# A change to a kernel

A Trainium2 kernel in Tile for eight cores. Each change is traced through the code before it is run; then its result is given, and at the end why.

## The inputs

From the reference program:

~~~python
D_MODEL = 1024
BATCH = 1
SEQ = 512
DEPTH = 1
MLA_HEADS = 8
MLA_NOPE_DIM = 64
MLA_ROPE_DIM = 32
MLA_V_DIM = 64
MLA_Q_RANK = 256
MLA_KV_RANK = 128
MOBA_HEADS = 8
MOBA_HEAD_DIM = 64
MOBA_BLOCK = 256
MOBA_TOPK = 3
MOBA_Q_CHUNK = 32
D_FF = 4 * D_MODEL
ROPE_THETA = 10000.0
NORM_EPS = 1e-6
Q_BLOCK = 128
NEG_INF = -1e30
MLA_WIDTH = MLA_HEADS * MLA_V_DIM
MOBA_WIDTH = MOBA_HEADS * MOBA_HEAD_DIM
MIX_WIDTH = MLA_WIDTH + MOBA_WIDTH
IN_COLS = MLA_Q_RANK + MLA_KV_RANK + MLA_ROPE_DIM + 3 * MOBA_WIDTH
kernel_name = 'hymba_mla_moba_sandwich_layer'
_drawn_inputs = setup_float32
def setup_float32(seed: int = 0) -> dict:
    key = jax.random.key(0)
    ks = jax.random.split(key, 14)
    def nrm(k, shape, scale):
        return jax.random.normal(k, shape, jnp.float32) * scale
    def gain(k, n):
        return 1.0 + 0.05 * jax.random.normal(k, (DEPTH, n), jnp.float32)
    return {
        'x': nrm(ks[0], (BATCH, SEQ, D_MODEL), 1.0),
        'attn_pre_g': gain(ks[1], D_MODEL),
        'w_in': nrm(ks[2], (DEPTH, D_MODEL, IN_COLS), D_MODEL ** -0.5),
        'mla_q_norm_g': gain(ks[3], MLA_Q_RANK),
        'w_mla_q_up': nrm(ks[4], (DEPTH, MLA_Q_RANK, MLA_HEADS * (MLA_NOPE_DIM + MLA_ROPE_DIM)), MLA_Q_RANK ** -0.5),
        'mla_kv_norm_g': gain(ks[5], MLA_KV_RANK),
        'w_mla_kv_up': nrm(ks[6], (DEPTH, MLA_KV_RANK, MLA_HEADS * (MLA_NOPE_DIM + MLA_V_DIM)), MLA_KV_RANK ** -0.5),
        'w_out': nrm(ks[7], (DEPTH, MIX_WIDTH, D_MODEL), MIX_WIDTH ** -0.5),
        'attn_post_g': gain(ks[8], D_MODEL),
        'mlp_pre_g': gain(ks[9], D_MODEL),
        'w_up': nrm(ks[10], (DEPTH, D_MODEL, D_FF), D_MODEL ** -0.5),
        'w_down': nrm(ks[11], (DEPTH, D_FF, D_MODEL), D_FF ** -0.5),
        'mlp_post_g': gain(ks[12], D_MODEL),
    }
def setup_float32(seed=0):
    import zlib
    import numpy as np
    out = dict(_drawn_inputs(seed))
    spreads = {}
    factors = {}
    for name, (base, spread) in spreads.items():
        noise = np.random.default_rng([zlib.crc32(name.encode()), seed]).standard_normal(out[name].shape)
        drawn = base * np.exp(spread * noise) if base else spread * noise
        out[name] = __import__('jax').numpy.asarray(drawn.astype(out[name].dtype))
    for name, factor in factors.items():
        out[name] = (out[name] * factor).astype(out[name].dtype)
    return out
def setup_inputs():
    return {k: jnp.asarray(v).astype(jnp.bfloat16) for k, v in setup_float32(0).items()}
~~~

## The kernel

This version passes the check below.

~~~python
import math
import ml_dtypes
import numpy as np
import concourse.bass as bass
from concourse import mybir
BF = mybir.dt.bfloat16
F32 = mybir.dt.float32
ACT = mybir.ActivationFunctionType
ALU = mybir.AluOpType
AX = mybir.AxisListType
GROUPS = [list(range(8))]
EPS = 1e-6
S, D = 512, 1024
def input_shard_spec():
    eight = ("core_a", "core_b", "hbm")
    return {
        "x": (None, eight, None),
        "w_mla_q_up": (None, None, eight),
        "w_mla_kv_up": (None, None, eight),
        "w_up": (None, None, eight),
        "w_down": (None, eight, None),
    }
def _tables():
    bf = ml_dtypes.bfloat16
    pos = np.arange(S, dtype=np.float32)
    def angles(half):
        inv = (1.0 / (np.float32(10000.0) ** (np.arange(half, dtype=np.float32) / np.float32(half)))).astype(np.float32)
        return pos[:, None] * inv[None, :]
    a64 = angles(32)
    a32 = angles(16)
    cs = np.concatenate([np.cos(a64).T, np.sin(a64).T], axis=1)
    tabm = np.concatenate([np.cos(a32)[:, np.arange(32) % 16].T, np.sin(a32)[:, np.arange(32) % 16].T], axis=0)
    tabm = tabm.reshape(64, 8, 2, 32).transpose(0, 2, 1, 3).reshape(64, 512).astype(bf)
    sel = np.zeros((128, 64), np.float32)
    for k in range(128):
        for e in range(2):
            sel[k, 32 * e + 16 * e + k % 16] = 1.0
    pa = np.arange(128)
    pair = ((pa[:, None] % 32 == pa[None, :] % 32) / 1024.0).astype(np.float32)
    tabs = np.concatenate([sel, pair], axis=1).astype(bf)
    kr = np.zeros((8, 64, 64), np.float32)
    for r in range(8):
        for t in range(64):
            tok = 64 * r + t
            c, s = np.cos(a32[tok]), np.sin(a32[tok])
            kr[r, t] = np.concatenate([c, c, -s, s])
    return cs.astype(bf), tabs, tabm, kr
def kernel(tc, ins, outs):
    nc = tc.nc
    PE, DVE, SC, GP, SP = nc.tensor, nc.vector, nc.scalar, nc.gpsimd, nc.sync
    ET = mybir.EngineType
    out = outs[0][0]
    names = ("cs", "tabs", "tabm", "kr")
    cs_d, tabs_d, tabm_d, kr_d = (
        nc.inline_tensor(a, name="t_" + n) for n, a in zip(names, _tables())
    )
    def low():
        return nc.allow_low_precision(reason="sums of 256 squares, accumulated in fp32, rounded once as matmul operands")
    def after(inst, earlier):
        tc.add_manual_dep(
            inst.ins,
            earlier.ins.name,
            mybir.DependencyInfo(mybir.DependencyClass.Sync, mybir.DependencyReason.DATA),
            reason="keep the DMA engines free for the exchange",
        )
    with tc.sbuf_pool(name="sb", bufs=1) as sb, tc.psum_pool(name="ps", bufs=7) as ps, tc.psum_pool(
        name="pw", bufs=1
    ) as pw:
        def T(name, shape, dt=BF):
            return sb.tile(shape, dt, name=name)
        def bank(dt=F32):
            return ps.tile([128, 1024 if dt == BF else 512], dt, name="bank", tag="bank")
        uTo = T("uTo", [128, 8, 64])
        uTg = [T(f"uTg{i}", [128, 4, 512]) for i in range(2)]
        cTo = T("cTo", [128, 4, 64])
        cTg = [T("cTg0", [128, 8, 2, 64]), T("cTg1", [128, 512])]
        kT = [T(f"kT{h}", [128, 512]) for h in range(2)]
        mixT = [T(f"mixT{e}", [128, 8, 32]) for e in range(2)]
        mixR = [T(f"mixR{e}", [128, 8, 32]) for e in range(2)]
        u2To = T("u2To", [128, 2, 2, 4, 32])
        u2Tg = [T(f"u2Tg{i}", [128, 8, (2, 2, 4, 4, 4)[i], 32]) for i in range(5)]
        yP = [T(f"yP{i}", [128, 1024]) for i in range(4)]
        yR = [T(f"yR{i}", [128, 1024]) for i in range(4)]
        oB = [T(f"oB{i}", [128, 256]) for i in range(3)]
        oG = [T(f"oG{i}", [(32, 16, 16)[i], 8, 1024]) for i in range(3)]
        shared = [uTg[0], uTg[1], *cTg, kT[0], *mixR, *u2Tg, *yR, *oG]
        wt = T("wt", [128, 512])
        def spare(dt=F32):
            return pw.tile([128, 1024 if dt == BF else 512], dt, name="spare", tag="spare")
        def warm(n, cols=512):
            wps = spare()
            for _ in range(n):
                PE.matmul(wps[:, 0:cols], wt[:, 0:128], wt[:, 0:cols], start=True, stop=True)
        with (
            tc.collective(replica_groups=GROUPS, shared_outs=[t[:] for t in shared], sems=30) as cc,
            tc.manual_schedule(engines={ET.PE, ET.SP, ET.Pool}),
        ):
            sems = iter(cc.sems)
            def exchange(dst, src, **pattern):
                sem = next(sems)
                inc = cc.remote_dma_broadcast_einops(dst, src, remote_sem=sem, **pattern)
                trigger = cc.last_trigger
                cc.wait_inc(sem, inc, acquire=[dst])
                return trigger
            DVE.memset(wt[:], 0.0)
            xn = T("xn", [64, 1024])
            SP.dma_start(out=xn[:], in_=ins["x"][0])
            w_in = ins["w_in"][0].rearrange("(k p) c -> p k c", p=128)
            wlat = T("wlat", [128, 8, 416])
            SC.dma_start(out=wlat[:, 0:4], in_=w_in[:, 0:4, 0:416])
            g8 = T("g8", [8, 128])
            SP.dma_start(out=g8[:], in_=ins["attn_pre_g"][0].rearrange("(k p) -> k p", p=128))
            SP.dma_start(out=wlat[:, 4:8], in_=w_in[:, 4:8, 0:416])
            SC.preload_act_table_set("natural_log_exp_and_others")
            ones = T("ones", [128, 128])
            DVE.memset(ones[:], 1.0)
            zeros = T("zeros", [128, 256])
            DVE.memset(zeros[:], 0.0)
            def select(dst, src, pattern, base, step, op, fill):
                GP.affine_select(
                    out=dst, in_=src, pattern=pattern, compare_op=op, fill=fill, base=base, channel_multiplier=step
                )
            ident_t = T("ident", [128, 128])
            ident = ident_t[:]
            select(ident, ones[:], [[-1, 128]], 0, 1, ALU.is_equal, 0.0)
            pid_gp = GP.partition_id()
            krt = T("krt", [64, 64], F32)
            GP.dma_start(out=krt[:], in_=kr_d[bass.ds(pid_gp, 1), :, :])
            rot_t = T("rot", [128, 128])
            rotm = rot_t[:]
            rot4 = rotm.rearrange("p (b h i) -> p b h i", b=2, h=2)
            zero4 = zeros[:, 0:128].rearrange("p (b h i) -> p b h i", b=2, h=2)
            select(rot4[:, :, 0], zero4[:, :, 0], [[-64, 2], [-1, 32]], -32, 1, ALU.not_equal, -1.0)
            select(rot4[:, :, 1], zero4[:, :, 1], [[-64, 2], [-1, 32]], 0, 1, ALU.not_equal, 1.0)
            pid = SP.partition_id()
            gl = T("gl", [4, 128])
            DVE.memset(gl[:], 1.0)
            cs = T("cs", [32, 1024])
            SP.dma_start(out=cs[:], in_=cs_d[:, :])
            wqk = T("wqk", [128, 8, 128])
            wv = T("wv", [128, 8, 64])
            SP.dma_start(out=wqk[:, :, 0:64], in_=w_in[:, :, bass.ds(pid * 64 + 416, 64)])
            SP.dma_start(out=wqk[:, :, 64:128], in_=w_in[:, :, bass.ds(pid * 64 + 928, 64)])
            SP.dma_start(out=gl[0:2, :], in_=ins["mla_q_norm_g"][0].rearrange("(k p) -> k p", p=128))
            SP.dma_start(out=gl[2:3, :], in_=ins["mla_kv_norm_g"][0].rearrange("(k p) -> k p", p=128))
            epst = T("epst", [128, 1], F32)
            DVE.memset(epst[:], EPS)
            lat = T("lat", [64, 512])
            DVE.memset(lat[:, 384:448], 0.0)
            qT = [T(f"qT{h}", [128, 512]) for h in range(2)]
            va = [T(f"va{h}", [128, 4, 65]) for h in range(2)]
            scale = [96.0**-0.5, 64.0**-0.5]
            junk = T("junk", [128, 512], F32)
            junk2 = T("junk2", [64, 512], F32)
            four = T("four", [32, 128])
            DVE.tensor_copy(
                four[:].rearrange("p (r c) -> p r c", r=4), ident[0:32, 0:32].unsqueeze(1).broadcast_to([32, 4, 32])
            )
            warm(8)
            def rsq(name, ms, lo=0, hi=128, power=-0.5, bias=None):
                ln = sb.tile([128, 1], F32, name=f"ln_{name}")
                SC.activation(ln[lo:hi], ms, ACT.Ln, bias=epst[lo:hi] if bias is None else bias)
                r = sb.tile([128, 1], F32, name=f"r_{name}")
                SC.activation(r[lo:hi], ln[lo:hi], ACT.Exp, scale=power)
                return r
            with tc.high_priority():
                ss0 = T("ss0", [64, 3], F32)
                SC.activation(junk[0:64, :], xn[:, 0:512], ACT.Square, scale=1.0 / 32.0, accum_out=ss0[:, 0:1])
                DVE.scalar_tensor_tensor(
                    junk2[:], xn[:, 512:1024], 1.0 / 1024.0, xn[:, 512:1024], ALU.mult, ALU.mult, accum_out=ss0[:, 1:2]
                )
                DVE.tensor_scalar(ss0[:, 2:3], ss0[:, 1:2], EPS, None, ALU.add)
                r0 = rsq("0", ss0[:, 0:1], 0, 64, bias=ss0[:, 2:3])
                diag = T("diag", [64, 64])
                DVE.tensor_scalar(diag[:], ident[0:64, 0:64], r0[0:64], None, ALU.mult)
            gps0 = bank(BF)
            PE.transpose(gps0[:, 0:8], g8[:], ident[0:8, 0:8])
            gT0 = T("gT0", [128, 8], F32)
            DVE.tensor_copy(gT0[:], gps0[:, 0:8])
            for i in range(2):
                tp = bank()
                for k in range(4):
                    PE.matmul(
                        tp[:, 64 * k : 64 * k + 64], xn[:, 512 * i + 128 * k : 512 * i + 128 * k + 128], diag[:], start=True, stop=True
                    )
                sent_u = DVE.tensor_tensor(
                    uTo[:, 4 * i : 4 * i + 4],
                    tp[:, 0:256].rearrange("p (k t) -> p k t", k=4),
                    gT0[:, 4 * i : 4 * i + 4].unsqueeze(2).broadcast_to([128, 4, 64]),
                    ALU.mult,
                )
                exchange(
                    uTg[i][:].rearrange("p k (r t) -> p k r t", r=8), uTo[:, 4 * i : 4 * i + 4], repeat="R p k t -> S p k R t"
                )
            mask = [T(f"mask{e}", [128, 256]) for e in range(2)]
            def make_mask(e):
                for r in range(4):
                    p = slice(32 * r, 32 * r + 32)
                    select(mask[e][p, :], zeros[p, :], [[-1, 256]], 64 * r + 32 * e, 1, ALU.is_ge, -1e30)
            make_mask(0)
            GP.memset(kT[1][64:65, :], 0.0)
            GP.memset(qT[1][64:65, :], 0.0)
            for h in range(2):
                GP.memset(va[h][:, :, 64:65], 1.0)
            wqu = T("wqu", [128, 2, 128])
            first = SP.dma_start(out=wqu[:, :, 0:96], in_=ins["w_mla_q_up"][0].rearrange("(k p) c -> p k c", p=128))
            after(first, sent_u)
            wkvu = T("wkvu", [128, 128])
            SP.dma_start(out=wkvu[:], in_=ins["w_mla_kv_up"][0])
            tabs = T("tabs", [128, 192])
            SP.dma_start(out=wv[:, 0:3], in_=w_in[:, 0:3, bass.ds(pid * 64 + 1440, 64)])
            sel = [tabs[:, 0:32], tabs[:, 32:64]]
            pair = tabs[:, 64:192]
            lps, lps2 = bank(), bank()
            for i in range(2):
                for k in range(4 * i, 4 * i + 4):
                    PE.matmul(lps[0:64, 0:256], uTo[:, k, :], wlat[:, k, 0:256], start=k == 0, stop=k == 7)
                for k in range(4 * i, 4 * i + 4):
                    PE.matmul(lps2[0:64, 0:160], uTo[:, k, :], wlat[:, k, 256:416], start=k == 0, stop=k == 7)
            cps = [bank(), bank()]
            for i in range(2):
                PE.matmul(
                    cps[i][:],
                    four[:],
                    cs[:, 512 * i : 512 * i + 512],
                    start=True,
                    stop=True,
                )
            ssl = T("ssl", [64, 2], F32)
            lnl = T("lnl", [64, 2], F32)
            rl = T("rl", [64, 2], F32)
            krr = T("krr", [64, 64], F32)
            cosq, sinq = T("cosq", [128, 512]), T("sinq", [128, 512])
            with tc.high_priority():
                SC.activation(junk[0:64, 0:256], lps[0:64, 0:256], ACT.Square, scale=1.0 / 16.0, accum_out=ssl[:, 0:1])
                SC.activation(
                    junk[0:64, 256:384], lps2[0:64, 0:128], ACT.Square, scale=128.0**-0.5, accum_out=ssl[:, 1:2]
                )
                SC.activation(lnl[:], ssl[:], ACT.Ln, bias=epst[0:64])
                SC.activation(rl[:], lnl[:], ACT.Exp, scale=-0.5)
                DVE.tensor_tensor(krr[:, 0:32], lps2[0:64, 128:160], krt[:, 0:32], ALU.mult)
                DVE.tensor_tensor(krr[:, 32:48], lps2[0:64, 144:160], krt[:, 32:48], ALU.mult)
                DVE.tensor_tensor(krr[:, 48:64], lps2[0:64, 128:144], krt[:, 48:64], ALU.mult)
                DVE.tensor_tensor(lat[:, 448:480], krr[:, 0:32], krr[:, 32:64], ALU.add)
                DVE.tensor_copy(lat[:, 480:512], lat[:, 448:480])
                DVE.tensor_scalar(lat[:, 0:256], lps[0:64, 0:256], rl[:, 0:1], None, ALU.mult)
                scaled = SC.activation(lat[:, 256:384], lps2[0:64, 0:128], ACT.Copy, scale=rl[:, 1:2])
            after(SC.activation(cosq[:], cps[0][:], ACT.Copy), scaled)
            after(SC.activation(sinq[:], cps[1][:], ACT.Copy), scaled)
            qps = bank()
            def project_qk(lo, hi):
                for k in range(lo, hi):
                    PE.matmul(qps[:], wqk[:, k, :], uTg[k // 4][:, k % 4, :], start=k == 0, stop=k == 7)
            project_qk(0, 1)
            gps1 = bank(BF)
            PE.transpose(gps1[:, 0:4], gl[:], ident[0:4, 0:4])
            gTl = T("gTl", [128, 4], F32)
            DVE.tensor_copy(gTl[:], gps1[:, 0:4])
            ltp = bank(BF)
            for j in range(4):
                PE.transpose(ltp[:, 64 * j : 64 * j + 64], lat[:, 128 * j : 128 * j + 128], ident[0:64, 0:64])
            for js in ((0, 1), (2, 3)):
                with tc.high_priority():
                    sent_c = DVE.tensor_tensor(
                        cTo[:, js[0] : js[1] + 1],
                        ltp[:, 64 * js[0] : 64 * js[1] + 64].rearrange("p (j t) -> p j t", j=2),
                        gTl[:, js[0] : js[1] + 1].unsqueeze(2).broadcast_to([128, 2, 64]),
                        ALU.mult,
                    )
            exchange(cTg[0][:], cTo[:, 0:2], repeat="R p k t -> S p R k t")
            exchange(cTg[1][:].rearrange("p (r t) -> p r t", r=8), cTo[:, 2], repeat="R p t -> S p R t")
            exchange(kT[0][64:128, :].rearrange("p (r t) -> p r t", r=8), cTo[64:128, 3], repeat="R p t -> S p R t")
            project_qk(1, 8)
            qraw = T("qraw", [128, 512])
            t1 = T("t1", [128, 512])
            t2 = T("t2", [128, 512])
            tabm = T("tabm", [128, 512])
            after(SP.dma_start(out=tabm[64:128, :], in_=tabm_d[:, :]), sent_c)
            SP.dma_start(out=wv[:, 3:8], in_=w_in[:, 3:8, bass.ds(pid * 64 + 1440, 64)])
            SP.dma_start(out=tabs[:], in_=tabs_d[:, :])
            g_rows = T("g_rows", [128, 768])
            wo = T("wo", [128, 8, 1024])
            xo = T("xo", [128, 2, 256])
            wo_d = ins["w_out"][0].rearrange("(t r p) d -> t p r d", t=2, p=64)
            def load_wo(i):
                for t in range(2):
                    SP.dma_start(out=wo[64 * t : 64 * t + 64, 4 * i : 4 * i + 4], in_=wo_d[t, :, 4 * i : 4 * i + 4])
            def load_gain(i, name):
                SP.dma_start(
                    out=g_rows[:, 256 * i : 256 * i + 256],
                    in_=ins[name][0].rearrange("(c f) -> c f", c=4).unsqueeze(1).broadcast_to([4, 32, 256]),
                )
            load_wo(0)
            load_gain(0, "attn_post_g")
            load_gain(1, "mlp_pre_g")
            load_wo(1)
            for c in range(4):
                SP.dma_start(
                    out=xo[32 * c : 32 * c + 32], in_=ins["x"][0].rearrange("(e t) (c f) -> c t e f", e=2, c=4)[c]
                )
            wup = T("wup", [128, 8, 512])
            wdn = T("wdn", [128, 4, 1024])
            wup_d = ins["w_up"][0].rearrange("(k p) c -> p k c", p=128)
            wdn_d = ins["w_down"][0].rearrange("(k p) c -> p k c", p=128)
            after(GP.tensor_scalar(wqu[:, :, 96:112], wqu[:, :, 80:96], -1.0, None, ALU.mult), sent_c)
            after(GP.tensor_copy(wqu[:, :, 112:128], wqu[:, :, 64:80]), sent_c)
            class Head:
                def __init__(self, h):
                    self.h = h
                    self.rows = (128, 65)[h]
                    self.nm = T(f"nm{h}", [128, 4], F32)
                    self.rec = T(f"rec{h}", [128, 4], F32)
                    self.p = {(e, g): T(f"p{h}{e}{g}", [128, 256 * (g + 1)]) for e in range(2) for g in range(2)}
                    self.pT = [T(f"pT{h}{e}", [128, 6, 128]) for e in range(2)]
                    self.s, self.sT, self.o = {}, {}, {}
                    self.dm = T(f"dm{h}", [128, 2, 128])
                    for g in range(2):
                        GP.memset(self.p[0, g][:, 256 * g + 224 : 256 * g + 256], 0.0)
                @staticmethod
                def keys(e, g):
                    return 256 * g + 224 + 32 * e
                def scores(self, e, g):
                    h, n_, b, n = self.h, self.rows, bank(), self.keys(e, g)
                    q = slice(256 * e + 128 * g, 256 * e + 128 * g + 128)
                    PE.matmul(b[:, 0:n], qT[h][0:n_, q], kT[h][0:n_, 0:n], start=True, stop=False)
                    PE.matmul(b[:, 256 * g : n], ident, mask[e][:, 0 : n - 256 * g], start=False, stop=True)
                    self.s[e, g] = b[:, 0:n]
                def maximum(self, e, g):
                    i = 2 * e + g
                    DVE.tensor_reduce(self.nm[:, i : i + 1], self.s[e, g], AX.X, ALU.max, negate=True)
                def probs(self, e, g):
                    i = 2 * e + g
                    SC.activation(
                        self.p[e, g][:, 0 : self.keys(e, g)], self.s[e, g], ACT.Exp, bias=self.nm[:, i : i + 1]
                    )
                def scoresT(self, g):
                    h, n_ = self.h, self.rows
                    b = self.sT[g] = bank()[:, 0 : 256 * (g + 1)].rearrange("p (k q) -> p k q", q=128)
                    for k in range(2 * g + 2):
                        PE.matmul(
                            b[:, k],
                            kT[h][0:n_, 128 * k : 128 * k + 128],
                            qT[h][0:n_, 128 * g : 128 * g + 128],
                            start=k == 0,
                            stop=False,
                        )
                    for k in range(2):
                        PE.matmul(b[:, 2 * g + k], mask[0][:, 128 * k : 128 * k + 128], ident, start=False, stop=False)
                def diagonal(self, g):
                    DVE.tensor_scalar(self.dm[:, g], ident, self.nm[:, g : g + 1], None, ALU.mult)
                def probsT(self, g):
                    n = 2 * g + 2
                    PE.matmul(
                        self.sT[g], ones[:], self.dm[:, g].unsqueeze(1).broadcast_to([128, n, 128]), start=False, stop=True
                    )
                    SC.activation(self.pT[0][:, 2 * g : 2 * g + n], self.sT[g], ACT.Exp)
                def transpose(self, e):
                    b = bank(BF)[:, 0:768].rearrange("p (j q) -> p j q", q=128)
                    for j in range(6):
                        g, k = (0, j) if j < 2 else (1, j - 2)
                        PE.transpose(b[:, j], self.p[e, g][:, 128 * k : 128 * k + 128], ident)
                    return self.pT[e][:], b
                def values(self, e):
                    b = bank()
                    for j in range(6):
                        g, k = (0, j) if j < 2 else (1, j - 2)
                        PE.matmul(
                            b[:, 65 * g : 65 * g + 65],
                            self.pT[e][:, j],
                            va[self.h][:, k, :],
                            start=k == 0,
                            stop=k == 2 * g + 1,
                        )
                    self.o[e] = b[:, 0:130].rearrange("p (g d) -> p g d", d=65)
                def reciprocal(self, e):
                    DVE.reciprocal(self.rec[:, 2 * e : 2 * e + 2].unsqueeze(2), self.o[e][:, :, 64:65])
                def normalise(self, e):
                    h = self.h
                    DVE.tensor_tensor(
                        on[e][:, :, 64 * h : 64 * h + 64],
                        self.o[e][:, :, 0:64],
                        self.rec[:, 2 * e : 2 * e + 2].unsqueeze(2).broadcast_to([128, 2, 64]),
                        ALU.mult,
                    )
            on = [T(f"on{e}", [128, 2, 128]) for e in range(2)]
            def mix(e):
                b = bank(BF)
                for g in range(2):
                    PE.transpose(b[:, 128 * g : 128 * g + 128], on[e][:, g, :], ident)
                return mixT[e][:], b[:, 0:256].rearrange("p (s t) -> p s t", t=32)
            def halves(t):
                return t.rearrange("p (e r i) -> p e r i", e=2, r=8)
            def cores(t):
                return t.rearrange("p (r e i) -> p e r i", e=2, r=8)
            def evac(pair):
                return SC.activation(*pair, ACT.Copy)
            moba, mla = Head(1), Head(0)
            gg = T("gg", [128, 256])
            xg = T("xg", [128, 2, 256])
            def project_v(ks):
                for k in ks:
                    for r in range(4):
                        PE.matmul(
                            vps[:, 64 * r : 64 * r + 64],
                            uTg[k // 4][:, k % 4, 128 * r : 128 * r + 128],
                            wv[:, k, :],
                            start=k == r == 0,
                            stop=k == 7 and r == 3,
                        )
            ss1 = T("ss1", [128, 2])
            ss2 = T("ss2", [128, 2])
            r2 = T("r2", [128, 2], F32)
            tg, tp1, ty = T("tg", [128, 2, 256], F32), T("tp1", [128, 2, 256], F32), {}
            h1 = T("h1", [128, 2, 256], F32)
            h1c = T("h1c", [128, 2, 256])
            def project_out(e):
                ty[e] = yps = bank()
                for r in range(8):
                    for c in range(4):
                        PE.matmul(
                            yps[32 * c : 32 * c + 32, 0:256],
                            mixR[e][:, r, :],
                            wo[:, r, 256 * c : 256 * c + 256],
                            start=r == 0,
                            stop=r == 7,
                            tile_position=(0, 32 * c),
                        )
            def post_out(e):
                yps = ty[e]
                with low():
                    SC.activation(junk[:, 0:256], yps[:, 0:256], ACT.Square, accum_out=ss1[:, e : e + 1])
                with tc.high_priority():
                    DVE.tensor_tensor(tg[:, e], yps[:, 0:256], gg[:], ALU.mult)
            r1 = {}
            def norm(e):
                mps = bank()
                PE.matmul(mps[:, 0:1], pair, ss1[:, e : e + 1], start=True, stop=True)
                r1[e] = rsq(f"1{e}", mps[:, 0:1])
            def h1_scaled(e):
                r = r1[e]
                for j in range(2):
                    c = slice(128 * j, 128 * j + 128)
                    DVE.scalar_tensor_tensor(h1c[:, e, c], tg[:, e, c], r[:], xg[:, e, c], ALU.mult, ALU.add)
            sent = {}
            def h1_transposed(e):
                for j in range(2):
                    c = slice(128 * j, 128 * j + 128)
                    tp = (bank if j else spare)(BF)
                    PE.transpose(tp[:, 0:128], h1c[:, e, c], ident)
                    src = tp[:, 0:128].rearrange("p (c t) -> p c t", c=4)
                    if j == 0:
                        sent[e] = SC.activation(u2To[:, e, j], src, ACT.Copy)
                    else:
                        DVE.tensor_copy(u2To[:, e, j], src)
                    if e == j == 0:
                        for i in range(2):
                            exchange(u2Tg[i][:], u2To[:, e, j, 2 * i : 2 * i + 2], repeat="R p c t -> S p R c t")
                    else:
                        exchange(u2Tg[2 * e + j + 1][:], u2To[:, e, j], repeat="R p c t -> S p R c t")
            def residual(e):
                after(DVE.tensor_tensor(tp1[:, e], ty[e][:, 0:256], g_rows[:, 0:256], ALU.mult), sent[e])
                DVE.scalar_tensor_tensor(h1[:, e], tp1[:, e], r1[e][:], xo[:, e], ALU.mult, ALU.add)
                with low():
                    SC.activation(junk[:, 0:256], h1[:, e], ACT.Square, accum_out=ss2[:, e : e + 1])
            with tc.manual_schedule(engines={ET.DVE, ET.Activation}):
                SC.activation(qraw[:], qps[:], ACT.Copy)
                DVE.tensor_tensor(t1[:], qraw[:], cosq[:], ALU.mult)
                GP.tensor_tensor(t2[:, 256:512], qraw[:, 256:512], sinq[:, 256:512], ALU.mult)
                make_mask(1)
                DVE.tensor_tensor(t2[:, 0:256], qraw[:, 0:256], sinq[:, 0:256], ALU.mult)
                mq, mk, mv, rps, vps = bank(), bank(), bank(), bank(), bank()
                for k in range(2):
                    PE.matmul(mq[:], wqu[:, k, :], cTg[0][:, :, k, :], start=k == 0, stop=k == 1)
                PE.matmul(mk[0:64, :], wkvu[:, 0:64], cTg[1][:], start=True, stop=True)
                def copy_q(h, e, src):
                    rows = src.shape[0]
                    SC.activation(halves(qT[h][0:rows, :])[:, e], cores(src)[:, e], ACT.Copy, scale=scale[h])
                copy_q(0, 0, mq[:])
                SC.activation(kT[0][0:64, :], mk[0:64, :], ACT.Copy)
                copy_q(0, 1, mq[:])
                def rope_q(e):
                    c = slice(256 * e, 256 * e + 256)
                    DVE.tensor_tensor(qT[0][64:128, c], qT[0][64:128, c], tabm[64:128, c], ALU.mult)
                rope_q(0)
                for r in range(4):
                    PE.matmul(
                        mv[:, 64 * r : 64 * r + 64],
                        cTg[1][:, 128 * r : 128 * r + 128],
                        wkvu[:, 64:128],
                        start=r == 0,
                        stop=r == 3,
                    )
                DVE.tensor_copy(va[0][:, :, 0:64], mv[:, 0:256].rearrange("p (q d) -> p q d", q=4))
                project_v(range(2))
                PE.matmul(rps[:], ident, t1[:], start=True, stop=False)
                PE.matmul(rps[:], rotm, t2[:], start=False, stop=True)
                mla.scores(0, 0)
                mla.scores(0, 1)
                copy_q(1, 0, rps[0:64, :])
                SC.activation(kT[1][0:64, :], rps[64:128, :], ACT.Copy)
                for g in range(2):
                    mla.maximum(0, g)
                    mla.probs(0, g)
                rope_q(1)
                project_v(range(2, 7))
                moba.scores(0, 0)
                moba.scores(0, 1)
                copy_q(1, 1, rps[0:64, :])
                project_v(range(7, 8))
                SC.activation(va[1][:, :, 0:64], vps[:, 0:256].rearrange("p (q d) -> p q d", q=4), ACT.Copy)
                moba.scoresT(0)
                moba.scoresT(1)
                for g in range(2):
                    moba.maximum(0, g)
                for g in range(2):
                    moba.diagonal(g)
                DVE.tensor_copy(*mla.transpose(0))
                for g in range(2):
                    moba.probsT(g)
                mla.scores(1, 0)
                mla.maximum(1, 0)
                mla.probs(1, 0)
                mla.values(0)
                mla.reciprocal(0)
                mla.normalise(0)
                moba.values(0)
                moba.reciprocal(0)
                moba.normalise(0)
                mla.scores(1, 1)
                mla.maximum(1, 1)
                GP.tensor_tensor(gg[:], g_rows[:, 0:256], g_rows[:, 256:512], ALU.mult)
                sent_m = evac(mix(0))
                exchange(mixR[0][:], mixT[0][:], rearrange="R p S t -> S p R t")
                for e in range(2):
                    GP.tensor_tensor(xg[:, e], xo[:, e], g_rows[:, 256:512], ALU.mult)
                after(SP.dma_start(out=wup[:, 0:2], in_=wup_d[:, 0:2]), sent_m)
                SP.dma_start(out=wup[:, 2:4], in_=wup_d[:, 2:4])
                SP.dma_start(out=wup[:, 4:6], in_=wup_d[:, 4:6])
                SP.dma_start(out=wup[:, 6:8], in_=wup_d[:, 6:8])
                SP.dma_start(out=wdn[:, 0:1], in_=wdn_d[:, 0:1])
                mla.probs(1, 1)
                for g in range(2):
                    moba.scores(1, g)
                    moba.maximum(1, g)
                    moba.probs(1, g)
                DVE.tensor_copy(*mla.transpose(1))
                project_out(0)
                post_out(0)
                norm(0)
                pT = moba.transpose(1)
                mla.values(1)
                warm(1)
                h1_scaled(0)
                h1_transposed(0)
                DVE.tensor_copy(*pT)
                mla.reciprocal(1)
                mla.normalise(1)
                warm(2)
                moba.values(1)
                moba.reciprocal(1)
                moba.normalise(1)
            aT = T("aT", [128, 4, 2, 256])
            def u2(e, j, c):
                return u2Tg[c // 2][:, :, c % 2, :] if e == j == 0 else u2Tg[2 * e + j + 1][:, :, c, :]
            def up(e, f, z, js, cs=range(4), between=None):
                for j in js:
                    if j == 1 and between is not None:
                        between()
                    for c in cs:
                        PE.matmul(
                            z[:, 0:256],
                            wup[:, 2 * c + j, 128 * f : 128 * f + 128],
                            u2(e, j, c).rearrange("p r (i a) -> p i r a", i=2),
                            start=j == c == 0,
                            stop=j == 1 and c == 3,
                        )
            def relu2(e, f, z):
                relu = T(f"relu{e}{f}", [128, 256], F32)
                SC.activation(relu[:], z[:, 0:256], ACT.Relu)
                DVE.scalar_tensor_tensor(aT[:, f, e], z[:, 0:256], 0.0, relu[:], ALU.max, ALU.mult)
            def down(q, h, between=None):
                c = slice(512 * h, 512 * h + 512)
                def tokens(f):
                    return aT[:, f, q // 2, 128 * (q % 2) : 128 * (q % 2) + 128]
                if q == 3 and h == 1:
                    for i in range(2):
                        dps, n = bank(), slice(512 + 256 * i, 768 + 256 * i)
                        for f in range(4):
                            PE.matmul(dps[:, 0:256], tokens(f), wdn[:, f, n], start=f == 0, stop=f == 3)
                        if i == 0:
                            DVE.tensor_copy(yP[q][:, n], dps[:, 0:256])
                        else:
                            last = SC.activation(yP[q][:, n], dps[:, 0:256], ACT.Copy)
                        exchange(yR[q][:, n], yP[q][:, n], rearrange="R (S a) f -> S (R a) f")
                else:
                    dps = bank()
                    for f in range(4):
                        PE.matmul(dps[:], tokens(f), wdn[:, f, c], start=f == 0, stop=f == 3)
                        if f == 2 and between is not None:
                            between()
                    if h == 0:
                        SC.activation(yP[q][:, c], dps[:], ACT.Copy)
                    else:
                        DVE.tensor_copy(yP[q][:, c], dps[:])
                if q == 3 and h == 0:
                    exchange(yR[q][:, c], yP[q][:, c], rearrange="R (S a) f -> S (R a) f")
                elif q < 3 and h == 1:
                    exchange(yR[q][:], yP[q][:], rearrange="R (S a) f -> S (R a) f")
                else:
                    return last if q == 3 else None
            def down_both(q, between=None):
                dps = [bank(), bank()]
                for fs in ((0, 1, 2), (3,)):
                    for h in range(2):
                        for f in fs:
                            if f == 1 and h == 1 and between is not None:
                                between()
                            PE.matmul(
                                dps[h][:],
                                aT[:, f, q // 2, 128 * (q % 2) : 128 * (q % 2) + 128],
                                wdn[:, f, 512 * h : 512 * h + 512],
                                start=f == 0,
                                stop=f == 3,
                            )
                SC.activation(yP[q][:, 0:512], dps[0][:], ACT.Copy)
                sent = DVE.tensor_copy(yP[q][:, 512:1024], dps[1][:])
                exchange(yR[q][:], yP[q][:], rearrange="R (S a) f -> S (R a) f")
                return sent
            ov = out.rearrange("(r e t) f -> e t r f", r=8, e=2)
            class Last:
                def __init__(self, n, e, quarters):
                    self.n, self.e, self.quarters = n, e, quarters
                def reduce(self, i):
                    if i == self.quarters[0]:
                        self.ps = bank()
                    for c in range(4):
                        PE.matmul(
                            self.ps[32 * c : 32 * c + 32, 0:256],
                            sel[i],
                            yR[2 * self.e + i][:, 256 * c : 256 * c + 256],
                            start=i == self.quarters[0],
                            stop=i == self.quarters[-1],
                            tile_position=(0, 32 * c),
                        )
                def squares(self):
                    e = self.e
                    self.ss = T(f"ssf{self.n}", [128, 1])
                    self.t = T(f"tf{self.n}", [128, 256], F32)
                    with tc.high_priority(), low():
                        SC.activation(
                            junk[:, 0:256], self.ps[:, 0:256], ACT.Square, scale=r2[:, e : e + 1], accum_out=self.ss[:]
                        )
                        DVE.scalar_tensor_tensor(
                            self.t[:], self.ps[:, 0:256], r2[:, e : e + 1], g_rows[:, 512:768], ALU.mult, ALU.mult
                        )
                def send(self):
                    n, e = self.n, self.e
                    with tc.high_priority():
                        mps = bank()
                        PE.matmul(mps[:, 0:1], pair, self.ss[:], start=True, stop=True)
                        r = rsq(f"f{n}", mps[:, 0:1])
                        DVE.scalar_tensor_tensor(oB[n][:], self.t[:], r[:], h1[:, e], ALU.mult, ALU.add)
                def gather(self):
                    n, lo, rows = self.n, 16 * self.quarters[0], 16 * len(self.quarters)
                    for c in range(4):
                        p = slice(32 * c + lo, 32 * c + lo + rows)
                        exchange(oG[n][:, :, 256 * c : 256 * c + 256], oB[n][p, :], repeat="R p f -> S p R f")
                def store(self, queues, behind=None):
                    lo, rows = 16 * self.quarters[0], 16 * len(self.quarters)
                    for i, queue in enumerate(queues):
                        cols = slice(512 * i, 512 * i + 512)
                        d = queue.dma_start(out=ov[self.e][lo : lo + rows, :, cols], in_=oG[self.n][:, :, cols])
                        if behind is not None:
                            after(d, behind[i])
            z = [bank() for _ in range(4)]
            with tc.manual_schedule(engines={ET.DVE, ET.Activation}):
                for f in range(4):
                    up(0, f, z[f], (0,), (0, 1))
                sent_m = evac(mix(1))
                exchange(mixR[1][:], mixT[1][:], rearrange="R p S t -> S p R t")
                after(SP.dma_start(out=wdn[:, 1:2], in_=wdn_d[:, 1:2]), sent_m)
                SP.dma_start(out=wdn[:, 2:4], in_=wdn_d[:, 2:4])
                load_gain(2, "mlp_post_g")
                for f in range(4):
                    up(0, f, z[f], (0,), (2, 3))
                residual(0)
                up(0, 0, z[0], (1,))
                relu2(0, 0, z[0])
                project_out(1)
                post_out(1)
                up(0, 1, z[1], (1,))
                relu2(0, 1, z[1])
                norm(1)
                up(0, 2, z[2], (1,))
                relu2(0, 2, z[2])
                h1_scaled(1)
                up(0, 3, z[3], (1,))
                relu2(0, 3, z[3])
                def send_h1():
                    h1_transposed(1)
                    residual(1)
                down_both(0, send_h1)
            down_both(1)
            mps2 = bank()
            PE.matmul(mps2[:, 0:2], pair, ss2[:], start=True, stop=True)
            ln2 = T("ln2", [128, 2], F32)
            SC.activation(ln2[:], mps2[:, 0:2], ACT.Ln, bias=epst[:])
            SC.activation(r2[:], ln2[:], ACT.Exp, scale=-1.0)
            first, third, fourth = Last(0, 0, (0, 1)), Last(1, 1, (0,)), Last(2, 1, (1,))
            for f in range(4):
                if f == 2:
                    first.reduce(0)
                elif f == 3:
                    first.reduce(1)
                    first.squares()
                zf = bank()
                up(1, f, zf, (0, 1))
                relu2(1, f, zf)
            first.send()
            first.gather()
            sent_y = down_both(2)
            down(3, 0)
            last = down(3, 1)
            first.store((SP, SP), (last, last))
            third.reduce(0)
            third.squares()
            warm(2)
            third.send()
            third.gather()
            fourth.reduce(1)
            fourth.squares()
            warm(2)
            fourth.send()
            third.store((SC, SC))
            fourth.gather()
            fourth.store((SP, SP))
~~~

## The check

Each version is built for the chip and then run in the instruction-level simulator with its race detector on. The run must end, and the outputs must be finite and agree with the reference within bounds. A version can fail by a data race, a semaphore race, a deadlock, NaN or inf, wrong values, a read of memory that it has not written, or a refusal by the build. The simulator fills memory that was never written with NaN and refuses most reads of bytes that still belong to an earlier tile. Tile gives a tile its slot at its first write; tiles of one tag take their slots in the order in which the code first writes them, while other ready work may be reordered; a deadlock over slots is found when the kernel is built.

## Change 1, to the kernel above

~~~diff
--- before.py
+++ after.py
@@ -78,7 +78,7 @@
         mixT = [T(f"mixT{e}", [128, 8, 32]) for e in range(2)]
         mixR = [T(f"mixR{e}", [128, 8, 32]) for e in range(2)]
         u2To = T("u2To", [128, 2, 2, 4, 32])
-        u2Tg = [T(f"u2Tg{i}", [128, 8, (2, 2, 4, 4, 4)[i], 32]) for i in range(5)]
+        u2Tg = [T(f"u2Tg{i}", [128, 8, (1, 1, 2, 4, 4, 4)[i], 32]) for i in range(6)]
         yP = [T(f"yP{i}", [128, 1024]) for i in range(4)]
         yR = [T(f"yR{i}", [128, 1024]) for i in range(4)]
         oB = [T(f"oB{i}", [128, 256]) for i in range(3)]
@@ -92,7 +92,7 @@
             for _ in range(n):
                 PE.matmul(wps[:, 0:cols], wt[:, 0:128], wt[:, 0:cols], start=True, stop=True)
         with (
-            tc.collective(replica_groups=GROUPS, shared_outs=[t[:] for t in shared], sems=30) as cc,
+            tc.collective(replica_groups=GROUPS, shared_outs=[t[:] for t in shared], sems=31) as cc,
             tc.manual_schedule(engines={ET.PE, ET.SP, ET.Pool}),
         ):
             sems = iter(cc.sems)
@@ -277,7 +277,6 @@
             tabm = T("tabm", [128, 512])
             after(SP.dma_start(out=tabm[64:128, :], in_=tabm_d[:, :]), sent_c)
             SP.dma_start(out=wv[:, 3:8], in_=w_in[:, 3:8, bass.ds(pid * 64 + 1440, 64)])
-            SP.dma_start(out=tabs[:], in_=tabs_d[:, :])
             g_rows = T("g_rows", [128, 768])
             wo = T("wo", [128, 8, 1024])
             xo = T("xo", [128, 2, 256])
@@ -294,10 +293,6 @@
             load_gain(0, "attn_post_g")
             load_gain(1, "mlp_pre_g")
             load_wo(1)
-            for c in range(4):
-                SP.dma_start(
-                    out=xo[32 * c : 32 * c + 32], in_=ins["x"][0].rearrange("(e t) (c f) -> c t e f", e=2, c=4)[c]
-                )
             wup = T("wup", [128, 8, 512])
             wdn = T("wdn", [128, 4, 1024])
             wup_d = ins["w_up"][0].rearrange("(k p) c -> p k c", p=128)
@@ -453,10 +448,10 @@
                     else:
                         DVE.tensor_copy(u2To[:, e, j], src)
                     if e == j == 0:
-                        for i in range(2):
-                            exchange(u2Tg[i][:], u2To[:, e, j, 2 * i : 2 * i + 2], repeat="R p c t -> S p R c t")
+                        for i, cs in enumerate((slice(0, 1), slice(1, 2), slice(2, 4))):
+                            exchange(u2Tg[i][:], u2To[:, e, j, cs], repeat="R p c t -> S p R c t")
                     else:
-                        exchange(u2Tg[2 * e + j + 1][:], u2To[:, e, j], repeat="R p c t -> S p R c t")
+                        exchange(u2Tg[2 * e + j + 2][:], u2To[:, e, j], repeat="R p c t -> S p R c t")
             def residual(e):
                 after(DVE.tensor_tensor(tp1[:, e], ty[e][:, 0:256], g_rows[:, 0:256], ALU.mult), sent[e])
                 DVE.scalar_tensor_tensor(h1[:, e], tp1[:, e], r1[e][:], xo[:, e], ALU.mult, ALU.add)
@@ -533,7 +528,14 @@
                 exchange(mixR[0][:], mixT[0][:], rearrange="R p S t -> S p R t")
                 for e in range(2):
                     GP.tensor_tensor(xg[:, e], xo[:, e], g_rows[:, 256:512], ALU.mult)
-                after(SP.dma_start(out=wup[:, 0:2], in_=wup_d[:, 0:2]), sent_m)
+                for c in range(4):
+                    d = SP.dma_start(
+                        out=xo[32 * c : 32 * c + 32], in_=ins["x"][0].rearrange("(e t) (c f) -> c t e f", e=2, c=4)[c]
+                    )
+                    if c == 0:
+                        after(d, sent_m)
+                SP.dma_start(out=tabs[:], in_=tabs_d[:, :])
+                SP.dma_start(out=wup[:, 0:2], in_=wup_d[:, 0:2])
                 SP.dma_start(out=wup[:, 2:4], in_=wup_d[:, 2:4])
                 SP.dma_start(out=wup[:, 4:6], in_=wup_d[:, 4:6])
                 SP.dma_start(out=wup[:, 6:8], in_=wup_d[:, 6:8])
@@ -561,7 +563,9 @@
                 moba.normalise(1)
             aT = T("aT", [128, 4, 2, 256])
             def u2(e, j, c):
-                return u2Tg[c // 2][:, :, c % 2, :] if e == j == 0 else u2Tg[2 * e + j + 1][:, :, c, :]
+                if e == j == 0:
+                    return u2Tg[min(c, 2)][:, :, max(c - 2, 0), :]
+                return u2Tg[2 * e + j + 2][:, :, c, :]
             def up(e, f, z, js, cs=range(4), between=None):
                 for j in js:
                     if j == 1 and between is not None:
@@ -674,8 +678,9 @@
                             after(d, behind[i])
             z = [bank() for _ in range(4)]
             with tc.manual_schedule(engines={ET.DVE, ET.Activation}):
-                for f in range(4):
-                    up(0, f, z[f], (0,), (0, 1))
+                for c in range(2):
+                    for f in range(4):
+                        up(0, f, z[f], (0,), (c,))
                 sent_m = evac(mix(1))
                 exchange(mixR[1][:], mixT[1][:], rearrange="R p S t -> S p R t")
                 after(SP.dma_start(out=wdn[:, 1:2], in_=wdn_d[:, 1:2]), sent_m)
~~~

### Trace

1. The hunks, in order.
 - `u2Tg`: five tiles with c-extents (2,2,4,4,4) become six with (1,1,2,4,4,4). All are in `shared`.
 - `sems=30` becomes `sems=31`.
 - The load of `tabs` [128,192] is removed from the group after `wv[:, 3:8]`.
 - The four loads of `xo` [128,2,256] after `load_wo(1)` are removed.
 - `h1_transposed`: the (e,j)=(0,0) exchange is split into three over c-slices 0:1, 1:2, 2:4. Other indices become `2 * e + j + 2`.
 - In the attention block, the `xo` loads and the `tabs` load are placed after the two `GP.tensor_tensor(xg...)`. `after(..., sent_m)` moves from the first `wup` load to the first `xo` load.
 - `u2(e, j, c)` is re-indexed.
 - The first `up` loop becomes c outer, f inner, over the four `z` banks.

2. Space of `u2Tg`. Before: 8·32·2·(2+2+4+4+4) = 512·16 = 8192 B per partition. After: 512·(1+1+2+4+4+4) = 8192 B. There is no growth, and each allocation is a multiple of 512 B. Closed.

3. Semaphores. Is 31 enough? `exchange` takes `next(sems)` each call. `uTg`: 2. `cTg[0]`, `cTg[1]`, `kT[0]`: 3. `mixR`: 2. `u2Tg`: 3 for (0,0), then 1 each for (0,1), (1,0), (1,1), so 6. `yR`: `down_both` for q = 0, 1, 2 gives 3, `down(3,0)` gives 1, `down(3,1)` gives 2, so 6. `gather`: 3 objects of 4, so 12. The sum is 2+3+2+6+6+12 = 31, and the old sum with 5 is 30. Each exchange keeps a semaphore of its own, so no wait is met by another exchange's increments.

4. The exchange split. `enumerate((slice(0, 1), slice(1, 2), slice(2, 4)))` sends `u2To[:, 0, 0, 0:1]` of shape [128,1,32] to `u2Tg[0]` of [128,8,1,32]; i=1 likewise; i=2 sends [128,2,32] to [128,8,2,32]. The pattern `R p c t -> S p R c t` fits each. For the rest: (0,1) goes to index 3, (1,0) to 4, (1,1) to 5, each of extent 4. The source is written before, by `sent[e] = SC.activation(u2To[:, e, j], src, ACT.Copy)`.

5. The reader `u2`. For (0,0): c=0 gives `u2Tg[0][:, :, 0]`; c=1 gives `u2Tg[1][:, :, 0]`; c=2 gives `u2Tg[2][:, :, 0]`; c=3 gives `u2Tg[2][:, :, 1]`. These are the blocks that step 4 sent. For (1,1), `2*1+1+2` = 5 on both sides. Indexing closes.

6. The `up` loop. Can the new order damage accumulation? With c=0, f=0..3 each issues `start=True` into its own bank `z[f]`; with c=1 each adds with `start=False`. The Trainium skill's PSUM page says a starting matmul clears bits only in its own bank, over the quadrants it writes. Four distinct `bank()` tiles of a seven-slot tag hold the four sums, so no group is cleared by another. Then c=2,3 and j=1 follow with stop at j=1, c=3. Each z gets eight matmuls, as before. Closed.

7. `tabs`. Who reads it before the new load? `sel` and `pair` are only views. The first read is in `norm(0)`: `PE.matmul(mps[:, 0:1], pair, ...)`, called after `project_out(0)` and `post_out(0)`. The new `SP.dma_start(out=tabs[:], in_=tabs_d[:, :])` is written above those calls. The read therefore depends on the load. `sel` is read only in `Last.reduce`, much later. Closed.

8. Does the new wait close a cycle on SP? The first `xo` load waits for `sent_m = evac(mix(0))`. That needs `on[0]`, hence `mla.normalise(0)`, `moba.normalise(0)`, and loads already ahead on SP (`wv[:, 3:8]`, `tabm`). None needs `tabs`, `xo` or `wup`. The exchange of `mixR[0]` precedes the loads and needs only `mixT[0]`. No cycle arises through `sent_m`. The `wup` loads stay behind the first `xo` load on the SP queue for issue, and PE reads of `wup` depend on their own loads.

9. `xo`. Who writes it before its first read? The only writer is now the loop `out=xo[32 * c : 32 * c + 32]`, with c=0 on partitions 0–31, c=1 on 32–63, c=3 on 96–127. The order in the new text is:
 `exchange(mixR[0][:], ...)`
 `for e in range(2): GP.tensor_tensor(xg[:, e], xo[:, e], g_rows[:, 256:512], ALU.mult)`
 `for c in range(4): d = SP.dma_start(out=xo[...` 
 Thus trip e=0 reads `xo[:, 0]` and e=1 reads `xo[:, 1]`, both before any write of `xo` in program order. In the old text, the four loads stood after `load_wo(1)`, ahead of this read.

10. Could dependency tracking turn the order around? Dependencies are derived from each tile's access history as instructions are traced. At the `xg` reads that history holds no write, so no read-after-write edge exists. The later DMA writes get a write-after-read edge on the Pool reads instead, which pins the read first. `manual_schedule` includes Pool and SP, and it cannot supply a missing data edge. `xo = T("xo", [128, 2, 256])` only names the tile; a slot is given at the first write, so at the read `xo` does not even hold a slot. No memset of `xo` and no other alias exists. The suspicion is followed to a failure.

11. How does it show? Both operands of the Pool op are legal otherwise (SBUF, same partitions); the fault is the content of `xo`. Either the tile is refused as read before being written, or the read meets bytes never written or of another tile. If the latter were allowed through, `xg` would carry NaN into `h1c` by `DVE.scalar_tensor_tensor(h1c..., tg, r, xg, ...)`, then into `u2To`, to all cores and the output. A cycle between the slot given at the write and the write waiting for the read is conceivable in the builder, but the printed lines do not settle its form. The root event is the read of unwritten memory.

12. `residual(e)` reads `xo[:, e]` after the loads in program order, so that read alone is sound. It does not help `xg`.

13. Weighing. The exchange split, the 31 semaphores, the re-indexing and the bank order all close. One fault stands, certain on every schedule: `GP.tensor_tensor(xg[:, e], xo[:, e], ...)` precedes the only writer of `xo`. It is met before any of the new exchanges matter. The forecast is failure as a read of a tile that nothing has written, with NaN downstream or a refusal at build as the less likely forms of the same fault.

Verdict before the run: it reads memory that it has not written, or goes out of bounds (chance of passing: 3 in 100).

### Result

The version read memory that it had not written, or went out of bounds.

~~~text
concourse.bass_interp.WorkerFailure: Worker process crashed during simulation: 1 (exit code 1), 2 (exit code 1), 3 (exit code 1), 4 (exit code 1), 5 (exit code 1), 6 (exit code 1), 7 (exit code 1), 8 (exit code 1)
Worker 1 raised RuntimeError: Attempt to read data for sbuf tensor xo_330 (id: 84) accessed memory that's uninitialized
(The other workers' errors are in this exception's `raised`, and on stderr.)
~~~

## Trying a fix

Step 9 of the trace found it: the message's `xo_330` is the tile `xo`, read by `GP.tensor_tensor(xg[:, e], xo[:, e], ...)` above its only loads. Worker 1's text is printed; workers 2 to 8 are only listed as crashed. The multiply has to follow the four loads.

~~~diff
--- before.py
+++ after.py
@@ -527,6 +527,4 @@
                 sent_m = evac(mix(0))
                 exchange(mixR[0][:], mixT[0][:], rearrange="R p S t -> S p R t")
-                for e in range(2):
-                    GP.tensor_tensor(xg[:, e], xo[:, e], g_rows[:, 256:512], ALU.mult)
                 for c in range(4):
                     d = SP.dma_start(
@@ -535,4 +533,6 @@
                     if c == 0:
                         after(d, sent_m)
+                for e in range(2):
+                    GP.tensor_tensor(xg[:, e], xo[:, e], g_rows[:, 256:512], ALU.mult)
                 SP.dma_start(out=tabs[:], in_=tabs_d[:, :])
                 SP.dma_start(out=wup[:, 0:2], in_=wup_d[:, 0:2])
~~~

Both multiplies now trace after all four `xo` loads, so they wait for written data. Pool waits for `xo` only after the send of `mixR[0]`, and `sent_m` needs nothing from `xg`, so no cycle arises. `norm(0)` still follows the load of `tabs`. Tiles and the 31 semaphores are unchanged. What remains is a fault in the split exchange that the early stop hid; the indices and counts close, so a pass is likely. Chance of passing: 91 in 100.

The patched version passed the check.

The run confirms that the order of the multiplies was the fault and that the split exchange hid no second one in simulation; the patched version was not run on a chip. The patch cures the fault: both multiplies now wait for loaded data. It keeps every part of the change and adds only the order that the data needs. It gives up nothing that was sound: Pool cannot rightly pass the multiplies before `xo` arrives, and in the first kernel they waited for the loads too.

## Why change 1 failed

Dependencies follow the order in which accesses are written: a read traced before a tile's first write gets no wait on that write. The rule comes from the language and the code's order. Before the change, the loads below `load_wo(1)` stood above the multiplies and protected them.

A chip would be harmed too (not run): nothing makes the Pool multiply wait for the loads, so `xg` would be built from leftover SBUF bytes and enter `h1c` on every core.

The trace in hindsight. Steps 9 and 10 decided it, and both hold against the code. Recounted: 2+3+2+6+6+12 = 31 semaphores, 8192 B of `u2Tg` before and after, eight matmuls per `z` bank; all hold. Step 11 left open whether a refusal or NaN would show; the result settles it as a refused read in simulation. Step 11's possible builder cycle did not appear, since the build went through. The pass of the patched version, which keeps the rest of the change, supports steps 3 to 8 in the simulator.

To carry over. When a load is moved later in a Tile kernel, list the readers that need the loaded data and check that each still stands below the load in the written order, including reads on another engine such as an early Pool precomputation.
